# A change to a kernel

A Trainium2 kernel in Tile for eight cores. Each change is traced through the code before it is run; then its result is given, and at the end why.

## The inputs

From the reference program:

~~~python
D_MODEL = 1024
BATCH = 1
SEQ = 1024
DEPTH = 2
CHUNK = 64
HEAD_DIM = 64
N_HEADS = D_MODEL // HEAD_DIM
A_BLOCK = 128
A_GROUP_CH = 128
A_WIDTH = D_MODEL
A_GROUPS = A_WIDTH // A_GROUP_CH
B_HEADS = N_HEADS
IDX_HEADS = 8
IDX_DIM = 64
TOPK_MAX = 256
Q_BLOCK = 128
C_HEADS = N_HEADS
C_KV_HEADS = N_HEADS // 8
WINDOW = 128
WINDOW_CHUNKS = WINDOW // CHUNK
N_BUCKETS = 32
MAX_DISTANCE = 128
D_FF = 4 * D_MODEL
EPS = 1e-6
N_EVEN = (DEPTH + 1) // 2
N_ODD = DEPTH // 2
EVEN_IN_WIDTHS = (A_WIDTH, A_WIDTH, B_HEADS * HEAD_DIM, HEAD_DIM, HEAD_DIM,
                  IDX_HEADS * IDX_DIM, IDX_DIM, IDX_HEADS)
EVEN_OUT_WIDTH = A_WIDTH + B_HEADS * HEAD_DIM
ODD_IN_WIDTH = C_HEADS * HEAD_DIM + 2 * C_KV_HEADS * HEAD_DIM
kernel_name = "hybrid_streaming_gmlp_dsa_swa_block"
_drawn_inputs = setup_float32
def setup_float32(seed: int = 0) -> dict:
    key = jax.random.key(0)
    ks = jax.random.split(key, 16)
    f32 = jnp.float32
    nrm = lambda k, shape, scale: jax.random.normal(k, shape, f32) * scale
    return {
        "x": nrm(ks[0], (BATCH, SEQ, D_MODEL), 1.0),
        "rel_bias": nrm(ks[1], (N_BUCKETS, N_HEADS), 0.5),
        "norm_g": 1.0 + nrm(ks[2], (DEPTH, 4, D_MODEL), 0.05),
        "ffn_w1": nrm(ks[3], (DEPTH, D_MODEL, D_FF), D_MODEL ** -0.5),
        "ffn_w2": nrm(ks[4], (DEPTH, D_FF, D_MODEL), D_FF ** -0.5),
        "ab_w_in": nrm(ks[5], (N_EVEN, D_MODEL, sum(EVEN_IN_WIDTHS)), D_MODEL ** -0.5),
        "ab_w_out": nrm(ks[6], (N_EVEN, EVEN_OUT_WIDTH, D_MODEL), EVEN_OUT_WIDTH ** -0.5),
        "a_w_s": nrm(ks[7], (N_EVEN, A_GROUPS, A_BLOCK, A_BLOCK), A_BLOCK ** -0.5),
        "a_b_s": 1.0 + nrm(ks[8], (N_EVEN, A_GROUPS, A_BLOCK), 0.01),
        "a_ln_g": 1.0 + nrm(ks[9], (N_EVEN, A_WIDTH), 0.05),
        "a_ln_b": nrm(ks[10], (N_EVEN, A_WIDTH), 0.02),
        "c_w_in": nrm(ks[11], (N_ODD, D_MODEL, ODD_IN_WIDTH), D_MODEL ** -0.5),
        "c_w_out": nrm(ks[12], (N_ODD, C_HEADS * HEAD_DIM, D_MODEL), (C_HEADS * HEAD_DIM) ** -0.5),
        "c_sinks": nrm(ks[13], (N_ODD, C_HEADS), 1.0),
    }
def setup_float32(seed=0):
    import zlib
    import numpy as np
    out = dict(_drawn_inputs(seed))
    spreads = {}
    factors = {}
    for name, (base, spread) in spreads.items():
        noise = np.random.default_rng([zlib.crc32(name.encode()), seed]).standard_normal(out[name].shape)
        drawn = base * np.exp(spread * noise) if base else spread * noise
        out[name] = __import__('jax').numpy.asarray(drawn.astype(out[name].dtype))
    for name, factor in factors.items():
        out[name] = (out[name] * factor).astype(out[name].dtype)
    return out
def setup_inputs():
    return {k: jnp.asarray(v).astype(jnp.bfloat16) for k, v in setup_float32(0).items()}
~~~

## The kernel

This version passes the check below.

~~~python
import math
from contextlib import ExitStack
import ml_dtypes
import numpy as np
import concourse.bass as bass
from concourse import mybir
BF = mybir.dt.bfloat16
F32 = mybir.dt.float32
ACT = mybir.ActivationFunctionType
ALU = mybir.AluOpType
AX = mybir.AxisListType
NEG = -30000.0
NEG2 = -65536.0
BIG = -1.0e30
EPS = 1e-6
NIT = 10
DEPTH_DMA = 3
GATE = 13
RG = [list(range(8))]
def input_shard_spec():
    return {"x": (None, ("core_a", "core_b", "hbm"), None)}
def _bucket_onehot():
    rel = np.arange(-255, 128)
    n = np.abs(rel)
    nf = np.maximum(n, 1).astype(np.float32)
    large = 8 + (np.log(nf / np.float32(8)) / np.float32(math.log(16.0)) * np.float32(8)).astype(np.int32)
    large = np.minimum(large, 15)
    b = np.where(rel > 0, 16, 0) + np.where(n < 8, n, large)
    oh = np.zeros((32, 384), np.float32)
    oh[b, np.arange(383)] = 1.0
    oh[15, :383] -= 1.0
    return oh.astype(ml_dtypes.bfloat16)
def kernel(tc, ins, outs):
    nc = tc.nc
    out = outs[0]
    bf = lambda a: np.ascontiguousarray(a).astype(ml_dtypes.bfloat16)
    SYNC = mybir.DependencyInfo(mybir.DependencyClass.Sync, mybir.DependencyReason.DATA)
    c_id = nc.inline_tensor(bf(np.concatenate([np.eye(128), np.eye(128)[::-1]], axis=1)), name="c_id")
    c_oh = nc.inline_tensor(_bucket_onehot(), name="c_oh")
    pm = np.zeros((1, 1792), np.float32)
    pm[:, :896] = BIG
    c_pm = nc.inline_tensor(bf(pm), name="c_pm")
    hm = np.zeros((1, 8 * 64), np.float32)
    hm[:, :64] = NEG
    c_hm = nc.inline_tensor(bf(hm), name="c_hm")
    sel10 = np.zeros((8, 8, 128), np.float32)
    for g in range(8):
        sel10[g, g] = 1.0
    c_sel = nc.inline_tensor(bf(sel10.reshape(8, 1024)), name="c_sel")
    pw = 3.0 ** -np.arange(1, NIT + 2)
    pw = np.concatenate([pw, np.stack([-2 * pw, -pw], axis=1).reshape(-1)]).astype(np.float32)[None]
    c_pw = nc.inline_tensor(pw, name="c_pw")
    vec_d = nc.dram_tensor("vec_d", [16, 384], BF)
    x = ins["x"]
    kpn = lambda w: w.rearrange("(k p) n -> p k n", p=128)
    w3 = kpn(ins["ab_w_in"][0])
    wo3 = kpn(ins["ab_w_out"][0])
    c3 = kpn(ins["c_w_in"][0])
    co3 = kpn(ins["c_w_out"][0])
    ng = ins["norm_g"]
    ET = mybir.EngineType
    es = ExitStack()
    early = ExitStack()
    attn = ExitStack()
    with es, tc.manual_schedule(engines={ET.PE, ET.Activation, ET.DVE, ET.Pool, ET.SP}):
        pool = lambda name, bufs=1, st=es, **k: st.enter_context(tc.sbuf_pool(name=name, bufs=bufs, **k))
        cp = pool("const")
        ap = pool("act")
        wr = pool("wring", 6)
        psA = es.enter_context(tc.psum_pool(name="psA", bufs=2))
        psB = es.enter_context(tc.psum_pool(name="psB", bufs=2))
        psC = es.enter_context(tc.psum_pool(name="psC", bufs=2))
        ep = pool("early", 1, early)
        rings = [wr] * 6
        state = {"n": 0}
        wdmas = []
        def big():
            return psA.tile([128, 1024], F32, name="big")
        def bank(dt=F32):
            return psB.tile([128, 512 if dt == F32 else 1024], dt, name="bank" + ("f" if dt == F32 else "b"), tag="bank")
        def small():
            return psC.tile([128, 512], F32, name="small")
        def wdma(o, i):
            d = nc.sync.dma_start(out=o, in_=i)
            if len(wdmas) >= DEPTH_DMA:
                tc.add_manual_dep(d.ins, wdmas[-DEPTH_DMA].ins.name, SYNC, reason="weight load pacing")
            if state.get("after"):
                state["after"][1] -= 1
                tc.add_manual_dep(d.ins, state["after"][0].ins.name, SYNC, reason="exchange first")
                if not state["after"][1]:
                    state["after"] = None
            wdmas.append(d)
        def load_w(src):
            t = rings[state["n"] % len(rings)].tile([128, 8, 1024], BF, name="w")
            state["n"] += 1
            for k in range(0, 8, 2):
                wdma(t[:, k:k + 2, :], src[:, k:k + 2, :])
            return t
        xt = ap.tile([128, 1024], BF, name="xt")
        nc.sync.dma_start(out=xt[:], in_=x[0])
        mhalf = cp.tile([128, 1], F32, name="mhalf")
        nc.vector.memset(mhalf[:], -0.5)
        junkV = cp.tile([128, 1024], BF, name="junkV")
        nc.vector.memset(junkV[:, 0:256], 0.5)
        warm = cp.tile([128, 1], F32, name="warm")
        nc.scalar.activation(warm[:], mhalf[:], ACT.Gelu)
        ngr = ep.tile([64, 128], BF, name="ngr")
        nc.scalar.dma_start(out=ngr[:], in_=ng.rearrange("l i (k p) -> (l i k) p", p=128))
        idf = cp.tile([128, 256], BF, name="idf")
        nc.sync.dma_start(out=idf[:], in_=c_id[:, :])
        ident, flip = idf[:, 0:128], idf[:, 128:256]
        widx = ep.tile([128, 8, 712], BF, name="widx", tag="widx")
        wdma(widx[:, :, 0:128], w3[:, :, 3072:3200])
        wdma(widx[:, :, 640:712], w3[:, :, 3712:3784])
        wdma(widx[:, :, 128:640], w3[:, :, 3200:3712])
        onesf = cp.tile([128, 128], F32, name="onesf")
        nc.vector.memset(onesf[:], 1.0)
        mine = ep.tile([128, 322], BF, name="mine")
        nc.vector.memset(mine[:, 320:322], 1.0)
        adm = ep.tile([128, 1024], BF, name="adm")
        nc.vector.memset(adm[:, 896:1024], 0.0)
        nc.vector.memset(adm[0:64, 960:1024], BIG)
        NPW = 3 * (NIT + 1)
        pwt = ep.tile([128, NPW], F32, name="pwt")
        nc.gpsimd.dma_start(out=pwt[:], in_=c_pw[0:1, :].to_broadcast([128, NPW]))
        oh = ep.tile([32, 384], BF, name="oh")
        nc.gpsimd.dma_start(out=oh[:], in_=c_oh[:, :])
        rb = ep.tile([32, 16], BF, name="rb")
        nc.gpsimd.dma_start(out=rb[:], in_=ins["rel_bias"][:, :])
        skb = cp.tile([128, 2, 16], BF, name="skb")
        G = ep.tile([128, 15, 322], BF, name="G")
        junkA = cp.tile([128, 1024], BF, name="junkA")
        def col(name, bufs=2, n=1):
            return cp.tile([128, n], F32, name=name, bufs=bufs)
        def rpow(v):
            r = col("rpow", 3)
            nc.gpsimd.tensor_tensor(out=r[:], in0=v, in1=mhalf[:], op=ALU.pow)
            return r
        def meansq(src, name):
            s = col(name)
            n = src.shape[1]
            nc.scalar.activation(junkA[:, 0:n], src, ACT.Square, scale=1.0 / 32.0, accum_out=s[:])
            return s
        def row_scale(r, p):
            dg = ap.tile([128, 128], F32, name="dg")
            nc.vector.tensor_scalar(out=dg[:], in0=ident, scalar1=r[:], scalar2=None, op0=ALU.mult)
            nc.tensor.matmul(p[:, 0:128], lhsT=onesf[:], rhs=dg[:], start=True, stop=True)
            return p
        def keep_warm(n):
            p = bank()
            for _ in range(n):
                nc.tensor.matmul(p[:, 0:256], lhsT=junkV[:, 0:128], rhs=junkV[:, 0:256], start=True, stop=True)
        keep_warm(12)
        ms = meansq(xt[:], "msx")
        vv = col("vv")
        nc.vector.tensor_scalar(out=vv[:], in0=ms[:], scalar1=EPS, scalar2=None, op0=ALU.add)
        gpb = bank(BF)
        nc.tensor.transpose(gpb[:, 0:64], ngr[:], ident[0:64, 0:64])
        gT = cp.tile([128, 64], F32, name="gT")
        nc.vector.tensor_copy(gT[:], gpb[:, 0:64])
        gcol = lambda l, i: gT[:, (l * 4 + i) * 8:(l * 4 + i) * 8 + 8]
        def transpose_half(src, n):
            t = bank(BF)
            for k in range(4):
                nc.tensor.transpose(t[:, k * 128:(k + 1) * 128], src[:, n * 512 + k * 128:n * 512 + (k + 1) * 128], ident)
            return t
        def evac_half(t, dst, n, g, ks=4):
            t3 = t[:, 0:512].rearrange("p (k q) -> p k q", k=4)
            if ks:
                nc.vector.tensor_tensor(out=dst[:, n * 4:n * 4 + ks, :], in0=t3[:, 0:ks, :], in1=g[:, n * 4:n * 4 + ks].unsqueeze(2).to_broadcast([128, ks, 128]), op=ALU.mult)
            for k in range(ks, 4):
                nc.scalar.activation(dst[:, n * 4 + k, :], t3[:, k, :], ACT.Copy, scale=g[:, n * 4 + k:n * 4 + k + 1])
        xT = ap.tile([128, 8, 128], BF, name="xT", bufs=2)
        tt = [transpose_half(xt[:], n) for n in range(2)]
        evac_half(tt[0], xT, 0, gcol(0, 0))
        evac_half(tt[1], xT, 1, gcol(0, 0), 2)
        r0 = rpow(vv[:])
        nc.gpsimd.memset(G[:, 0:7, :], 0.0)
        pk = small()
        for which, c0 in ((0, 0), (1, 640)):
            for half in range(2):
                for k in range(8):
                    nc.tensor.matmul(pk[half * 64:half * 64 + 64, which * 128:which * 128 + 128], lhsT=widx[:, k, c0:c0 + 64], rhs=xT[:, k, :], start=k == 0, stop=k == 7)
        for k in range(8):
            nc.tensor.matmul(pk[:, 256:320], lhsT=xT[:, k, :], rhs=widx[:, k, 64:128], start=k == 0, stop=k == 7)
        rps = row_scale(r0, small())
        rB = ep.tile([128, 128], F32, name="rB0")
        nc.vector.tensor_copy(rB[:], rps[:, 0:128])
        nc.vector.tensor_tensor(out=mine[:, 0:256].rearrange("p (a c) -> p a c", a=2), in0=pk[:, 0:256].rearrange("p (a c) -> p a c", a=2), in1=rB[:].unsqueeze(1).to_broadcast([128, 2, 128]), op=ALU.mult)
        mlast = nc.vector.tensor_scalar(out=mine[:, 256:320], in0=pk[:, 256:320], scalar1=r0[:], scalar2=None, op0=ALU.mult)
        state["after"] = [mlast, DEPTH_DMA]
        with tc.collective(replica_groups=RG, shared_outs=[G[:, 7:15, :]], sems=1) as cc:
            (recv,) = cc.sems
            inc = cc.remote_dma_broadcast_einops(G[:, 7:15, :], mine[:], remote_sem=recv, repeat="R p f -> S p R f")
            cc.wait_inc(recv, inc, acquire=[G[:, 7:15, :]])
        iqT = ep.tile([128, 4, 128], BF, name="iqT")
        ps = small()
        for k in range(8):
            nc.tensor.matmul(ps[:, 0:8], lhsT=xT[:, k, :], rhs=widx[:, k, 704:712], start=k == 0, stop=k == 7)
        iw = ep.tile([128, 8], F32, name="iw")
        nc.vector.tensor_copy(iw[:], ps[:, 0:8])
        diag = ep.tile([128, 8, 128], BF, name="diag")
        for hh in range(8):
            nc.vector.tensor_scalar(out=diag[:, hh, :], in0=ident, scalar1=iw[:, hh:hh + 1], scalar2=None, op0=ALU.mult)
        ps = small()
        for m in range(4):
            for k in range(8):
                nc.tensor.matmul(ps[:, m * 128:(m + 1) * 128], lhsT=widx[:, k, 128 + m * 128:256 + m * 128], rhs=xT[:, k, :], start=k == 0, stop=k == 7)
        keep_warm(12)
        nc.scalar.copy(iqT[:], ps[:].rearrange("p (m q) -> p m q", m=4))
        pid = nc.sync.partition_id()
        nc.sync.dma_start(out=adm[:, 0:896], in_=c_pm[0:1, bass.ds(pid * 128, 896)].to_broadcast([128, 896]))
        hmt = cp.tile([128, 64], BF, name="hmt")
        nc.sync.dma_start(out=hmt[:], in_=c_hm[0:1, bass.ds(pid * 64, 64)].to_broadcast([128, 64]))
        wq_v = load_w(w3[:, :, 1024:2048])
        D = {}
        D["gm"] = gm = ep.tile([128, 5, 1024], BF, name="gm", tag="widx")
        D["ug"], D["vh"], D["sv"] = gm[:, 2, :], gm[:, 3, :], gm[:, 4, :]
        nc.sync.dma_start(out=gm[:, 0, :], in_=ins["a_ln_g"][0:1, :].to_broadcast([128, 1024]))
        nc.sync.dma_start(out=gm[:, 1, :], in_=ins["a_ln_b"][0:1, :].to_broadcast([128, 1024]))
        wq_u = load_w(w3[:, :, 0:1024])
        wq_q = load_w(w3[:, :, 2048:3072])
        pidv = nc.vector.partition_id()
        ikT = ep.tile([128, 8, 128], BF, name="ikT")
        nc.vector.tensor_copy(ikT[:], G[:, bass.ds(pidv, 8), 128:256])
        xnT = ap.tile([128, 8, 128], BF, name="xT", bufs=2)
        nc.gpsimd.tensor_tensor(out=xnT[:], in0=xT[:], in1=rB[:].unsqueeze(1).to_broadcast([128, 8, 128]), op=ALU.mult)
        selt = ep.tile([8, 8, 128], BF, name="selt")
        nc.gpsimd.dma_start(out=selt[:], in_=c_sel.rearrange("a (b c) -> a b c", b=8))
        wsr = ep.tile([128, 8, 128], BF, name="wsr")
        nc.gpsimd.dma_start(out=wsr[:], in_=ins["a_w_s"][0].rearrange("g t s -> t g s"))
        bsr = ep.tile([8, 128], BF, name="bsr")
        nc.gpsimd.dma_start(out=bsr[:], in_=ins["a_b_s"][0])
        nc.gpsimd.dma_start(out=skb[:, 0, :], in_=ins["c_sinks"][0].unsqueeze(0).to_broadcast([128, 16]))
        nc.gpsimd.dma_start(out=skb[:, 1, :], in_=ins["rel_bias"][15].unsqueeze(0).to_broadcast([128, 16]))
        pidg = nc.gpsimd.partition_id()
        kT = ap.tile([128, 2, 8, 128], BF, name="kT")
        nc.gpsimd.memset(kT[64:128, 0], 0.0)
        nc.gpsimd.memset(kT[0:64, 1], 0.0)
        for half in range(2):
            nc.gpsimd.tensor_copy(kT[half * 64:half * 64 + 64, half], G[half * 64:half * 64 + 64, bass.ds(pidg, 8), 0:128])
        Vx = ap.tile([128, 8, 65], BF, name="Vx")
        nc.gpsimd.tensor_copy(Vx[:], G[:, bass.ds(pidg, 8), 256:321])
        scp = [psA.tile([128, 512], F32, name="scp", tag="big") for _ in range(2)]
        rlt = {}
        def iqk(hp):
            rls = [ep.tile([128, 1024], BF, name="rl", bufs=4) for _ in range(2)]
            for n in range(2):
                bs = [bank(), bank()] if n == 0 else [small(), small()]
                for e in range(2):
                    nc.tensor.matmul(bs[e][:], lhsT=iqT[e * 64:e * 64 + 64, hp, :], rhs=ikT[e * 64:e * 64 + 64, n * 4:n * 4 + 4, :], start=True, stop=True)
                nc.scalar.activation(rls[0][:, n * 512:(n + 1) * 512], bs[0][:], ACT.Relu)
                nc.vector.tensor_scalar(out=rls[1][:, n * 512:(n + 1) * 512], in0=bs[1][:], scalar1=0.0, scalar2=None, op0=ALU.max)
            rlt[hp] = rls
        def iacc(hp):
            for n in range(2):
                for e in range(2):
                    hh = hp * 2 + e
                    nc.tensor.matmul(scp[n][:], lhsT=diag[:, hh, :], rhs=rlt[hp][e][:, n * 512:(n + 1) * 512], start=hh == 0, stop=hh == 7)
        iqk(0)
        for hp in range(4):
            if hp < 3:
                iqk(hp + 1)
            iacc(hp)
        mn2 = ep.tile([128, 2], F32, name="mn2")
        mx2 = ep.tile([128, 2], F32, name="mx2")
        mn, mx = (ep.tile([128, 1], F32, name=n_) for n_ in ("mn", "mx"))
        sc = ep.tile([128, 1024], F32, name="sc")
        for n in range(2):
            sl = slice(n * 512, (n + 1) * 512)
            nc.vector.tensor_reduce(out=mn2[:, n:n + 1], in_=scp[n][:], axis=AX.X, op=ALU.min)
            nc.vector.tensor_tensor_reduce(out=sc[:, sl], in0=scp[n][:], in1=adm[:, sl], scale=1.0, scalar=-3.0e38, op0=ALU.add, op1=ALU.max, accum_out=mx2[:, n:n + 1])
        nc.vector.tensor_tensor(out=mn[:], in0=mn2[:, 0:1], in1=mn2[:, 1:2], op=ALU.min)
        nc.vector.tensor_tensor(out=mx[:], in0=mx2[:, 0:1], in1=mx2[:, 1:2], op=ALU.max)
        wd = ep.tile([128, 1], F32, name="wd")
        nc.vector.tensor_tensor(out=wd[:], in0=mx[:], in1=mn[:], op=ALU.subtract)
        ab = ep.tile([128, 1], F32, name="ab")
        nc.vector.scalar_tensor_tensor(out=ab[:], in0=mn[:], scalar=-1.0, in1=mx[:], op0=ALU.mult, op1=ALU.max)
        nc.vector.tensor_scalar(out=ab[:], in0=ab[:], scalar1=1e-5, scalar2=1e-20, op0=ALU.mult, op1=ALU.add)
        nc.vector.scalar_tensor_tensor(out=wd[:], in0=wd[:], scalar=1.001, in1=ab[:], op0=ALU.mult, op1=ALU.add)
        sp = ep.tile([128, NPW], F32, name="sp")
        nc.vector.tensor_scalar(out=sp[:], in0=pwt[:, 0:NPW], scalar1=wd[:], scalar2=None, op0=ALU.mult)
        spn = lambda it: sp[:, NIT + 1 + 2 * it:NIT + 3 + 2 * it]
        nc.vector.tensor_tensor(out=wd[:], in0=mn[:], in1=wd[:], op=ALU.add)
        tt_ = col("tt_", 2, 2)
        nc.vector.tensor_scalar(out=tt_[:], in0=spn(0), scalar1=wd[:], scalar2=None, op0=ALU.add)
        lo, hi = ep.tile([128, 1], F32, name="lo"), ep.tile([128, 1], F32, name="hi")
        def proj(wt):
            p = big()
            for n in range(2):
                for k in range(8):
                    nc.tensor.matmul(p[:, n * 512:(n + 1) * 512], lhsT=xnT[:, k, :], rhs=wt[:, k, n * 512:(n + 1) * 512], start=k == 0, stop=k == 7)
            return p
        def f_bias():
            vps = small()
            nc.tensor.matmul(vps[0:16, 0:384], lhsT=rb[:], rhs=oh[:], start=True, stop=True)
            vec = ep.tile([16, 384], BF, name="vec")
            nc.scalar.copy(vec[:], vps[0:16, 0:384])
            nc.gpsimd.dma_start(out=vec_d[:, :], in_=vec[:])
        def f_bias2():
            D["Bt"] = Bt = cp.tile([128, 16, 256], BF, name="Bt")
            src = bass.AP(tensor=vec_d[:, :].tensor, offset=0, ap=[[1, 128], [384, 16], [1, 256]])
            nc.gpsimd.dma_start(out=Bt[:], in_=src)
        def f_v():
            vp = proj(wq_v)
            D["vg"] = vg = ep.tile([128, 1024], F32, name="vg", tag="f4")
            nc.scalar.activation(vg[:], vp[:], ACT.Gelu)
        def f_v2():
            vg = D["vg"]
            st = ep.tile([128, 2, 6], F32, name="st")
            for n in range(2):
                nc.vector.bn_stats(st[:, n, :], vg[:, n * 512:(n + 1) * 512])
            mv = ep.tile([128, 2], F32, name="mv")
            nc.vector.bn_aggr(mv[:], st[:])
            ve = col("ve")
            nc.vector.tensor_scalar(out=ve[:], in0=mv[:, 1:2], scalar1=EPS, scalar2=None, op0=ALU.add)
            rv = rpow(ve[:])
            nb = col("nb")
            nc.gpsimd.tensor_tensor(out=nb[:], in0=mv[:, 0:1], in1=rv[:], op=ALU.mult)
            nc.gpsimd.tensor_scalar(out=D["vh"], in0=vg[:], scalar1=rv[:], scalar2=nb[:], op0=ALU.mult, op1=ALU.subtract)
        def f_u():
            up = proj(wq_u)
            nc.scalar.activation(D["ug"], up[:], ACT.Gelu)
        def f_ln():
            nc.gpsimd.tensor_tensor(out=D["vh"], in0=D["vh"], in1=D["gm"][:, 0, :], op=ALU.mult)
            nc.gpsimd.tensor_tensor(out=D["vh"], in0=D["vh"], in1=D["gm"][:, 1, :], op=ALU.add)
        def f_ws():
            D["wsT"] = wsT = ep.tile([128, 8, 128], BF, name="wsT")
            tp = bank(BF)
            for g in range(8):
                nc.tensor.transpose(tp[:, g * 128:(g + 1) * 128], wsr[:, g, :], ident)
            nc.scalar.copy(wsT[:], tp[:].rearrange("p (g t) -> p g t", g=8))
            nc.gpsimd.memset(wsT[64:128, :, 0:64], 0.0)
        def f_q():
            D["qT"] = qT = ap.tile([128, 8, 128], BF, name="qT", tag="qT")
            for m2 in range(2):
                ps = small()
                for m in range(4):
                    c0 = (m2 * 4 + m) * 128
                    for k in range(8):
                        nc.tensor.matmul(ps[:, m * 128:(m + 1) * 128], lhsT=wq_q[:, k, c0:c0 + 128], rhs=xnT[:, k, :], start=k == 0, stop=k == 7)
                nc.scalar.activation(qT[:, m2 * 4:m2 * 4 + 4, :], ps[:].rearrange("p (m q) -> p m q", m=4), ACT.Copy, scale=0.125)
        def f_sv():
            svp = big()
            for n in range(2):
                nc.tensor.matmul(svp[:, n * 512:(n + 1) * 512], lhsT=bsr[:], rhs=selt[0:8, n * 4:n * 4 + 4, :], start=True, stop=False)
                for g in range(4):
                    c0 = (n * 4 + g) * 128
                    nc.tensor.matmul(svp[:, c0:c0 + 128], lhsT=D["wsT"][:, n * 4 + g, :], rhs=D["vh"][:, c0:c0 + 128], start=False, stop=g == 3)
            nc.scalar.copy(D["sv"], svp[:])
            nc.gpsimd.tensor_tensor(out=D["sv"], in0=D["sv"], in1=D["ug"], op=ALU.mult)
        def f_aT():
            D["aT"] = aT = ap.tile([128, 8, 128], BF, name="xT", bufs=2)
            for n in range(2):
                t = transpose_half(D["sv"], n)
                nc.scalar.copy(aT[:, n * 4:n * 4 + 4, :], t[:, 0:512].rearrange("p (k q) -> p k q", k=4))
        def f_mixa():
            map_ = [small(), small()]
            for n in range(2):
                for k in range(8):
                    nc.tensor.matmul(map_[n][:], lhsT=D["aT"][:, k, :], rhs=wo_a[:, k, n * 512:(n + 1) * 512], start=k == 0, stop=k == 7)
            D["mixa"] = ap.tile([128, 1024], BF, name="mixa", tag="mixa")
            for n in range(2):
                nc.scalar.copy(D["mixa"][:, n * 512:(n + 1) * 512], map_[n][:])
        gB = cp.tile([128, 4, 1024], BF, name="gB")
        wo_a = load_w(wo3[:, 0:8, :])
        wo_b = load_w(wo3[:, 8:16, :])
        for j in range(4):
            nc.sync.dma_start(out=gB[:, j, :], in_=ng[j // 2, 1 + 2 * (j % 2):2 + 2 * (j % 2), :].to_broadcast([128, 1024]))
        fills = [[f_bias, f_v], [f_v2, f_ws], [f_bias2, f_u], [f_ln], [], [], [], [f_sv], [f_q], [f_aT]]
        for it in range(NIT):
            s = sp[:, it:it + 1]
            last = it == NIT - 1
            c1, c2 = col("c1"), col("c2")
            nc.scalar.activation(junkA[:], sc[:], ACT.Sign, bias=tt_[:, 1:2], scale=-1.0, accum_out=c2[:])
            nc.vector.tensor_scalar(out=junkV[:], in0=sc[:], scalar1=tt_[:, 0:1], scalar2=None, op0=ALU.is_lt, op1=ALU.add, accum_out=c1[:])
            bb_ = col("bb_", 2, 2)
            if last:
                nc.vector.tensor_tensor(out=bb_[:, 0:1], in0=tt_[:, 0:1], in1=s, op=ALU.subtract)
            else:
                nc.vector.tensor_scalar(out=bb_[:], in0=spn(it + 1), scalar1=tt_[:, 0:1], scalar2=None, op0=ALU.add)
            uu, dd = col("uu"), col("dd")
            nc.vector.tensor_scalar(out=uu[:], in0=c1[:], scalar1=768.0, scalar2=None, op0=ALU.is_le)
            nc.vector.scalar_tensor_tensor(out=dd[:], in0=c2[:], scalar=512.0, in1=uu[:], op0=ALU.is_le, op1=ALU.add)
            if last:
                nc.vector.scalar_tensor_tensor(out=lo[:], in0=s, scalar=dd[:], in1=bb_[:, 0:1], op0=ALU.mult, op1=ALU.add)
                nc.vector.tensor_tensor(out=hi[:], in0=lo[:], in1=s, op=ALU.add)
            else:
                tt_ = col("tt_", 2, 2)
                nc.vector.scalar_tensor_tensor(out=tt_[:], in0=s.to_broadcast([128, 2]), scalar=dd[:], in1=bb_[:], op0=ALU.mult, op1=ALU.add)
            for f in fills[it]:
                f()
        qT, Bt = D["qT"], D["Bt"]
        Lt, mlt = {}, {}
        def dsa_qk(hh):
            L = Lt[hh] = big()
            for n in range(2):
                nc.tensor.matmul(L[:, n * 512:(n + 1) * 512], lhsT=qT[:, hh // 2, :], rhs=kT[:, hh % 2, n * 4:n * 4 + 4, :], start=True, stop=n == 0)
            nc.tensor.matmul(L[:, 768:1024], lhsT=flip, rhs=Bt[:, hh, :], start=False, stop=True)
        nsel = ep.tile([128, 1], F32, name="nsel")
        nc.scalar.activation(junkA[:], sc[:], ACT.Sign, bias=hi[:], scale=-1.0, accum_out=nsel[:])
        nc.scalar.activation(warm[:], mhalf[:], ACT.Exp)
        dsa_qk(0)
        dsa_qk(1)
        f_mixa()
        mixa = D["mixa"]
        aa = ep.tile([128, 1024], BF, name="rl", bufs=4)
        nc.vector.tensor_scalar(out=aa[:], in0=sc[:], scalar1=hi[:], scalar2=NEG2, op0=ALU.is_lt, op1=ALU.mult)
        bb = ep.tile([128, 1024], BF, name="rl", bufs=4)
        nc.vector.tensor_scalar(out=bb[:], in0=sc[:], scalar1=lo[:], scalar2=NEG2, op0=ALU.is_lt, op1=ALU.mult)
        pf = ep.tile([128, 1024], F32, name="pf", tag="f4")
        nc.vector.tensor_tensor_scan(out=pf[:], data0=aa[:], data1=bb[:], initial=0.0, op0=ALU.add, op1=ALU.subtract)
        kk = ep.tile([128, 1], F32, name="kk")
        nc.vector.tensor_scalar(out=kk[:], in0=nsel[:], scalar1=-0.5 * NEG2, scalar2=(256 - 512 + 0.25) * -NEG2, op0=ALU.mult, op1=ALU.add)
        madd = ap.tile([128, 1024], BF, name="madd", tag="madd")
        nc.vector.scalar_tensor_tensor(out=madd[:], in0=pf[:], scalar=kk[:], in1=bb[:], op0=ALU.add, op1=ALU.min)
        nc.vector.tensor_tensor(out=madd[:], in0=madd[:], in1=aa[:], op=ALU.max)
        sink = cp.tile([128, 16], F32, name="sink")
        nc.gpsimd.tensor_sub(sink[:], skb[:, 0, :], skb[:, 1, :])
        early.close()
        wr2 = pool("wring2", 2, es, reuse_waits="tile")
        rings[:] = [wr] * 6 + [wr2] * 2
        state["n"] = 5
        at = pool("attn", 2, attn, reuse_waits="tile")
        bo = ap.tile([128, 1024], BF, name="bo")
        bT = ap.tile([128, 8, 128], BF, name="xT", bufs=2)
        Pt, PTt = {}, {}
        def dsa_ml(hh):
            ml = at.tile([128, 1024], F32, name="ml")
            nmx = col("nmx", 4)
            nc.vector.tensor_tensor_reduce(out=ml[:], in0=Lt[hh][:], in1=madd[:], scale=-1.0, scalar=3.0e38, op0=ALU.add, op1=ALU.min, accum_out=nmx[:])
            mlt[hh] = (ml, nmx)
        def dsa_exp(hh):
            ml, nmx = mlt[hh]
            P = Pt[hh] = at.tile([128, 1024], BF, name="P")
            nc.scalar.activation(P[:], ml[:], ACT.Exp, bias=nmx[:], scale=-1.0)
        def dsa_t(hh):
            tp = bank(BF)
            for b in range(8):
                nc.tensor.transpose(tp[:, b * 128:(b + 1) * 128], Pt[hh][:, b * 128:(b + 1) * 128], ident)
            PT = PTt[hh] = at.tile([128, 1024], BF, name="PT")
            if hh % 2 == 0 or hh == 7:
                nc.scalar.copy(PT[:], tp[:])
            else:
                nc.vector.tensor_copy(PT[:], tp[:])
        ovs = {}
        def dsa_pv(hh):
            hq, j = hh // 4, hh % 4
            if j == 0:
                ovs[hq] = small()
            ov = ovs[hq]
            for b in range(8):
                nc.tensor.matmul(ov[:, j * 65:j * 65 + 65], lhsT=PTt[hh][:, b * 128:(b + 1) * 128], rhs=Vx[:, b, :], start=b == 0, stop=b == 7)
            if j == 3:
                o3 = ov[:, 0:260].rearrange("p (j d) -> p j d", j=4)
                rc = col("rc", 2, 4)
                nc.vector.reciprocal(rc[:].unsqueeze(2), o3[:, :, 64:65])
                nc.vector.tensor_tensor(out=bo[:, hq * 256:(hq + 1) * 256].rearrange("p (j d) -> p j d", j=4), in0=o3[:, :, 0:64], in1=rc[:].unsqueeze(2).to_broadcast([128, 4, 64]), op=ALU.mult)
        def dsa_bT(hq):
            tb = bank(BF)
            for k in range(2):
                nc.tensor.transpose(tb[:, k * 128:(k + 1) * 128], bo[:, hq * 256 + k * 128:hq * 256 + (k + 1) * 128], ident)
            nc.scalar.copy(bT[:, hq * 2:hq * 2 + 2, :], tb[:, 0:256].rearrange("p (k q) -> p k q", k=2))
        for hh in range(2):
            dsa_ml(hh)
            dsa_exp(hh)
        for hh in range(16):
            if hh < 14:
                dsa_qk(hh + 2)
                dsa_ml(hh + 2)
            dsa_t(hh)
            if hh < 14:
                dsa_exp(hh + 2)
            if hh % 4 == 3 and hh > 4:
                dsa_bT(hh // 4 - 1)
            if hh:
                dsa_pv(hh - 1)
        mp = [psA.tile([128, 512], F32, name="mph", tag="big") for _ in range(2)]
        def wo_b_part(ks):
            for n in range(2):
                for k in ks:
                    nc.tensor.matmul(mp[n][:], lhsT=bT[:, k, :], rhs=wo_b[:, k, n * 512:(n + 1) * 512], start=False, stop=k == 7)
        for n in range(2):
            nc.tensor.matmul(mp[n][:], lhsT=ident, rhs=mixa[:, n * 512:(n + 1) * 512], start=True, stop=False)
        wo_b_part(range(2))
        dsa_pv(15)
        wo_b_part(range(2, 6))
        dsa_bT(3)
        wo_b_part(range(6, 8))
        attn.close()
        lp = pool("late", 1, es, reuse_waits="tile")
        def post(ps_, gb, extra):
            tg = lp.tile([128, 1024], F32, name="tg", tag="f4", bufs=2)
            a = meansq(ps_[0][:], "pA")
            b = meansq(ps_[1][:], "pB")
            for n in range(2):
                sl = slice(n * 512, (n + 1) * 512)
                nc.vector.tensor_tensor(out=tg[:, sl], in0=ps_[n][:], in1=gb[:, sl], op=ALU.mult)
            vv = col("vv")
            nc.vector.scalar_tensor_tensor(out=vv[:], in0=a[:], scalar=extra, in1=b[:], op0=ALU.add, op1=ALU.add)
            keep_warm(20)
            return tg, rpow(vv[:])
        def residual_T(tg, r, h, g):
            xb = ap.tile([128, 1024], BF, name="xbf")
            dst = ap.tile([128, 8, 128], BF, name="xT", bufs=2)
            tt = []
            for n in range(2):
                sl = slice(n * 512, (n + 1) * 512)
                nc.vector.scalar_tensor_tensor(out=xb[:, sl], in0=tg[:, sl], scalar=r[:], in1=h[:, sl], op0=ALU.mult, op1=ALU.add)
                tt.append(transpose_half(xb[:], n))
            evac_half(tt[0], dst, 0, g)
            evac_half(tt[1], dst, 1, g, 2)
            a, b = meansq(xb[:, 0:512], "mA"), meansq(xb[:, 512:1024], "mB")
            me = col("me")
            nc.vector.scalar_tensor_tensor(out=me[:], in0=a[:], scalar=EPS, in1=b[:], op0=ALU.add, op1=ALU.add)
            h2 = ap.tile([128, 1024], F32, name="h", bufs=2)
            return h2, dst, me
        def residual(h2, tg, r, h):
            nc.vector.scalar_tensor_tensor(out=h2[:], in0=tg[:], scalar=r[:], in1=h[:], op0=ALU.mult, op1=ALU.add)
        def ffn(xT, w1, w2, side=()):
            fp = [small(), small()]
            hts = {}
            def up(j):
                b_ = bank()
                for m in range(4):
                    c0 = (j % 2) * 512 + m * 128
                    for k in range(8):
                        nc.tensor.matmul(b_[:, m * 128:(m + 1) * 128], lhsT=w1[j // 2][:, k, c0:c0 + 128], rhs=xT[:, k, :], start=k == 0, stop=k == 7)
                rl = lp.tile([128, 512], F32, name="frl", tag="f4", bufs=2)
                nc.vector.tensor_scalar(out=rl[:], in0=b_[:], scalar1=0.0, scalar2=None, op0=ALU.max)
                hT = hts[j] = lp.tile([128, 512], BF, name="hT", tag="b2", bufs=4)
                nc.scalar.activation(hT[:], rl[:], ACT.Square)
            def down(j):
                for n in range(2):
                    for m in range(4):
                        kt = j * 4 + m
                        nc.tensor.matmul(fp[n][:], lhsT=hts[j][:, m * 128:(m + 1) * 128], rhs=w2[kt // 8][:, kt % 8, n * 512:(n + 1) * 512], start=kt == 0, stop=kt == 31)
            up(0)
            for j in range(8):
                if j < 7:
                    up(j + 1)
                if j < len(side):
                    side[j]()
                down(j)
            return fp
        def ffn_weights(l):
            w1, w2 = [], []
            for j in range(4):
                w1.append(load_w(kpn(ins["ffn_w1"][l])[:, :, j * 1024:(j + 1) * 1024]))
                w2.append(load_w(kpn(ins["ffn_w2"][l])[:, j * 8:(j + 1) * 8, :]))
            return w1, w2
        def ffn_eps(me):
            e4 = col("e4")
            nc.vector.scalar_tensor_tensor(out=e4[:], in0=me[:], scalar=EPS, in1=me[:], op0=ALU.mult, op1=ALU.mult)
            return e4
        tg, r = post(mp, gB[:, 0, :], EPS)
        w1, w2 = ffn_weights(0)
        h, xT, me = residual_T(tg, r, xt, gcol(0, 2))
        residual(h, tg, r, xt)
        e4 = ffn_eps(me)
        Bc = lp.tile([128, 16, 128], BF, name="Bc")
        nc.gpsimd.tensor_copy(Bc[0:64, :, :], Bt[0:64, :, 128:256])
        nc.gpsimd.tensor_copy(Bc[64:128, :, 0:64], Bt[64:128, :, 128:192])
        nc.gpsimd.tensor_tensor(out=Bc[64:128, :, 64:128], in0=Bt[64:128, :, 64:128], in1=hmt[64:128, :].unsqueeze(1).to_broadcast([64, 16, 64]), op=ALU.add)
        mine2 = lp.tile([128, 258], BF, name="mine2")
        v3 = mine2[:, 128:258].rearrange("p (j d) -> p j d", j=2)
        nc.gpsimd.memset(v3[:, :, 64:65], 1.0)
        G2 = lp.tile([128, 9, 258], BF, name="G2")
        nc.gpsimd.memset(G2[:, 0, :], 0.0)
        fp = ffn(xT, w1, w2)
        wk = ap.tile([128, 8, 128], BF, name="wk", tag="madd")
        wdma(wk[:], c3[:, :, 1024:1152])
        wv = ap.tile([128, 8, 128], BF, name="wv", tag="mixa")
        wdma(wv[:], c3[:, :, 1152:1280])
        wcq = load_w(c3[:, :, 0:1024])
        wco = load_w(co3)
        late_w = len(wdmas)
        w1, w2 = ffn_weights(1)
        late_pieces = wdmas[late_w:]
        tg, r = post(fp, gB[:, 1, :], e4[:])
        hp_ = h
        h, xT, me = residual_T(tg, r, hp_, gcol(1, 0))
        r2 = rpow(me[:])
        pk = small()
        for k in range(8):
            nc.tensor.matmul(pk[:, 0:128], lhsT=wk[:, k, :], rhs=xT[:, k, :], start=k == 0, stop=k == 7)
        for k in range(8):
            nc.tensor.matmul(pk[:, 128:256], lhsT=xT[:, k, :], rhs=wv[:, k, :], start=k == 0, stop=k == 7)
        qT2 = ap.tile([128, 8, 128], BF, name="qT2", tag="qT")
        def q_proj(kv, ps):
            for m in range(4):
                for k in range(8):
                    nc.tensor.matmul(ps[:, m * 128:(m + 1) * 128], lhsT=wcq[:, k, (kv * 4 + m) * 128:(kv * 4 + m + 1) * 128], rhs=xT[:, k, :], start=k == 0, stop=k == 7)
        def q_evac(kv, ps):
            nc.vector.scalar_tensor_tensor(out=qT2[:, kv * 4:kv * 4 + 4, :], in0=ps[:].rearrange("p (m q) -> p m q", m=4), scalar=0.125, in1=rB[:].unsqueeze(1).to_broadcast([128, 4, 128]), op0=ALU.mult, op1=ALU.mult)
        pq = [small(), bank()]
        q_proj(0, pq[0])
        rps = row_scale(r2, bank())
        rB = lp.tile([128, 128], F32, name="rB")
        nc.vector.tensor_copy(rB[:], rps[:, 0:128])
        kdB = lp.tile([128, 2, 128], BF, name="kdB")
        for kv in range(2):
            for half in range(2):
                nc.vector.tensor_tensor(out=kdB[half * 64:half * 64 + 64, kv, :], in0=pk[kv * 64:kv * 64 + 64, 0:128], in1=rB[kv * 64:kv * 64 + 64, :], op=ALU.mult)
        nc.vector.tensor_copy(mine2[:, 0:128].rearrange("p (j c) -> p j c", j=2), kdB[:, :, 64:128])
        mlast = nc.vector.tensor_scalar(out=v3[:, :, 0:64], in0=pk[:, 128:256].rearrange("p (j d) -> p j d", j=2), scalar1=r2[:], scalar2=None, op0=ALU.mult)
        for d in late_pieces[GATE:GATE + DEPTH_DMA]:
            tc.add_manual_dep(d.ins, mlast.ins.name, SYNC, reason="exchange first")
        with tc.collective(replica_groups=RG, shared_outs=[G2[:, 1:9, :]], sems=1) as cc:
            (recv,) = cc.sems
            inc = cc.remote_dma_broadcast_einops(G2[:, 1:9, :], mine2[:], remote_sem=recv, repeat="R p f -> S p R f")
            cc.wait_inc(recv, inc, acquire=[G2[:, 1:9, :]])
        q_proj(1, pq[1])
        q_evac(0, pq[0])
        kdA = lp.tile([128, 2, 128], BF, name="kdA")
        nc.vector.tensor_copy(kdA[:, :, 0:64], kdB[:, :, 0:64])
        Va = lp.tile([128, 130], BF, name="Va")
        nc.gpsimd.tensor_copy(Va[0:64, :], mine2[0:64, 128:258])
        q_evac(1, pq[1])
        Ls = [big(), big()]
        for kv in range(2):
            for par in range(2):
                nc.tensor.matmul(Ls[kv][:, par * 512:(par + 1) * 512], lhsT=flip, rhs=Bc[:, kv * 8 + par:kv * 8 + 8:2, :], start=True, stop=True)
        def swa_qk(kv, c, kk_):
            for j in range(4):
                for par in range(2):
                    o = par * 64
                    nc.tensor.matmul(Ls[kv][c * 64:c * 64 + 64, (par * 4 + j) * 128:(par * 4 + j + 1) * 128], lhsT=qT2[o:o + 64, kv * 4 + j, c * 64:c * 64 + 64], rhs=kk_[o:o + 64, kv, :], start=False, stop=True, skip_group_check=True)
        swa_qk(0, 1, kdB)
        nc.vector.tensor_copy(kdA[:, :, 64:128], G2[:, bass.ds(pidv, 1), 0:128].rearrange("p a (j c) -> p (a j) c", j=2))
        nc.gpsimd.tensor_copy(Va[64:128, :], G2[64:128, bass.ds(pidg, 1), 128:258].rearrange("p a c -> p (a c)"))
        swa_qk(0, 0, kdA)
        swa_qk(1, 1, kdB)
        swa_qk(1, 0, kdA)
        keep_warm(16)
        bo2 = ap.tile([128, 1024], BF, name="bo")
        b4 = bo2[:].rearrange("p (h d) -> p h d", d=64)
        skp = sink[:].rearrange("p (v j a) -> p v a j", v=2, a=2)
        pes, sks = [], []
        for kv in range(2):
            L3 = Ls[kv][:].rearrange("p (j c) -> p j c", j=8)
            sk = skp[:, kv]
            mx8 = col("mx8", 2, 8)
            m24 = mx8[:].rearrange("p (a j) -> p a j", a=2)
            nc.vector.tensor_reduce(out=mx8[:], in_=L3, axis=AX.X, op=ALU.max)
            nc.vector.tensor_tensor(out=m24, in0=m24, in1=sk, op=ALU.max)
            sb = lp.tile([128, 1032], F32, name="sb", tag="f4", bufs=2)
            pe = lp.tile([128, 1032], BF, name="pe", tag="b2", bufs=4)
            pes.append(pe)
            nc.vector.tensor_tensor(out=sb[:, 0:1024].rearrange("p (j c) -> p j c", j=8), in0=L3, in1=mx8[:].unsqueeze(2).to_broadcast([128, 8, 128]), op=ALU.subtract)
            nc.vector.tensor_tensor(out=sb[:, 1024:1032].rearrange("p (a j) -> p a j", a=2), in0=sk, in1=m24, op=ALU.subtract)
            if kv == 0:
                nc.scalar.activation(pe[:], sb[:], ACT.Exp)
        bT = ap.tile([128, 8, 128], BF, name="xT", bufs=2)
        for kv in range(2):
            pe = pes[kv]
            if kv == 1:
                nc.scalar.activation(pe[:], sb[:], ACT.Exp)
            tp = bank(BF)
            for j in range(8):
                nc.tensor.transpose(tp[:, j * 128:(j + 1) * 128], pe[:, j * 128:(j + 1) * 128], ident)
            keep_warm(6)
            PT = lp.tile([128, 1024], BF, name="PT2", tag="b2", bufs=4)
            nc.scalar.copy(PT[:, 0:512], tp[:, 0:512])
            if kv == 0:
                nc.scalar.copy(PT[:, 512:1024], tp[:, 512:1024])
            else:
                nc.vector.tensor_copy(PT[:, 512:1024], tp[:, 512:1024])
            for par in range(2):
                ov = small()
                for j in range(4):
                    c0 = (par * 4 + j) * 128
                    nc.tensor.matmul(ov[0:64, j * 65:(j + 1) * 65], lhsT=PT[:, c0:c0 + 64], rhs=Va[:, kv * 65:kv * 65 + 65], start=True, stop=True)
                    nc.tensor.matmul(ov[64:128, j * 65:(j + 1) * 65], lhsT=PT[:, c0 + 64:c0 + 128], rhs=mine2[:, 128 + kv * 65:193 + kv * 65], start=True, stop=True)
                o3 = ov[:, 0:260].rearrange("p (j d) -> p j d", j=4)
                den = col("den", 2, 4)
                nc.vector.tensor_tensor(out=den[:].unsqueeze(2), in0=o3[:, :, 64:65], in1=pe[:, 1024 + par * 4:1028 + par * 4].unsqueeze(2), op=ALU.add)
                nc.vector.reciprocal(den[:], den[:])
                nc.vector.tensor_tensor(out=b4[:, kv * 8 + par:kv * 8 + 8:2, :], in0=o3[:, :, 0:64], in1=den[:].unsqueeze(2).to_broadcast([128, 4, 64]), op=ALU.mult)
            keep_warm(6)
        residual(h, tg, r, hp_)
        for kv in range(2):
            t = transpose_half(bo2[:], kv)
            t3 = t[:, 0:512].rearrange("p (k q) -> p k q", k=4)
            if kv == 0:
                nc.scalar.copy(bT[:, 0:4, :], t3)
            else:
                nc.vector.tensor_copy(bT[:, 4:8, :], t3)
        mp = [small(), small()]
        for n in range(2):
            for k in range(8):
                nc.tensor.matmul(mp[n][:], lhsT=bT[:, k, :], rhs=wco[:, k, n * 512:(n + 1) * 512], start=k == 0, stop=k == 7)
        tg, r = post(mp, gB[:, 2, :], EPS)
        hp_ = h
        h, xT, me = residual_T(tg, r, hp_, gcol(1, 2))
        residual(h, tg, r, hp_)
        e4 = ffn_eps(me)
        fp = ffn(xT, w1, w2)
        tg, r = post(fp, gB[:, 3, :], e4[:])
        ho = ap.tile([128, 1024], BF, name="xbf")
        nc.vector.scalar_tensor_tensor(out=ho[:], in0=tg[:], scalar=r[:], in1=h[:], op0=ALU.mult, op1=ALU.add)
        every = wr.tile([128, 8, 1024], BF, name="w")
        with tc.collective(replica_groups=RG, shared_outs=[every[:]], sems=1) as cc:
            (recv,) = cc.sems
            inc = cc.remote_dma_broadcast_einops(every[:], ho[:], remote_sem=recv, repeat="R p f -> S p R f")
            cc.wait_inc(recv, inc, acquire=[every[:]])
        nc.sync.dma_start(out=out[0].rearrange("(r p) f -> p r f", p=128), in_=every[:])
~~~

## The check

Each version is built for the chip and then run in the instruction-level simulator with its race detector on. The run must end, and the outputs must be finite and agree with the reference within bounds. A version can fail by a data race, a semaphore race, a deadlock, NaN or inf, wrong values, a read of memory that it has not written, or a refusal by the build. The simulator fills memory that was never written with NaN and refuses most reads of bytes that still belong to an earlier tile. Tile gives a tile its slot at its first write; tiles of one tag take their slots in the order in which the code first writes them, while other ready work may be reordered; a deadlock over slots is found when the kernel is built.

## Change 1, to the kernel above

~~~diff
--- before.py
+++ after.py
@@ -4,6 +4,8 @@
 import numpy as np
 import concourse.bass as bass
 from concourse import mybir
+from concourse.libnrt import PhysicalAddress
+from concourse.replica_groups import get_dma_mask_from_physical, logical_to_physical_core_id
 BF = mybir.dt.bfloat16
 F32 = mybir.dt.float32
 ACT = mybir.ActivationFunctionType
@@ -698,10 +700,26 @@
         fp = ffn(xT, w1, w2)
         tg, r = post(fp, gB[:, 3, :], e4[:])
         ho = ap.tile([128, 1024], BF, name="xbf")
-        nc.vector.scalar_tensor_tensor(out=ho[:], in0=tg[:], scalar=r[:], in1=h[:], op0=ALU.mult, op1=ALU.add)
         every = wr.tile([128, 8, 1024], BF, name="w")
-        with tc.collective(replica_groups=RG, shared_outs=[every[:]], sems=1) as cc:
-            (recv,) = cc.sems
-            inc = cc.remote_dma_broadcast_einops(every[:], ho[:], remote_sem=recv, repeat="R p f -> S p R f")
-            cc.wait_inc(recv, inc, acquire=[every[:]])
-        nc.sync.dma_start(out=out[0].rearrange("(r p) f -> p r f", p=128), in_=every[:])
+        o3 = out[0].rearrange("(r p) f -> p r f", p=128)
+        for n in range(2):
+            sl = slice(n * 512, (n + 1) * 512)
+            nc.vector.scalar_tensor_tensor(out=ho[:, sl], in0=tg[:, sl], scalar=r[:], in1=h[:, sl], op0=ALU.mult, op1=ALU.add)
+        with tc.collective(replica_groups=RG, shared_outs=[every[:]], sems=2) as cc:
+            for arm in tc.SwitchCoreId([ET.Pool], n=128):
+                rank = arm.logical % 8
+                phys = lambda r_: logical_to_physical_core_id(arm.logical - rank + r_, arm.node_id_4)
+                to = PhysicalAddress.from_phys(phys(0), node_id=arm.node_id_4)
+                masks = [get_dma_mask_from_physical(phys(r_), phys(0)) for r_ in range(1, 8)]
+                for n in range(2):
+                    sl = slice(n * 512, (n + 1) * 512)
+                    if rank:
+                        cc.remote_dma(every[:, rank, sl], ho[:, sl], remote_sem=cc.sems[n], pid=to.pnc, routing_id=to.rid, dma_engine_mask=masks[rank - 1])
+                if not rank:
+                    cc.wait_entry_barrier(synchronizes=[every[:]])
+                    for n in range(2):
+                        cc.wait_inc(cc.sems[n], sum(bin(m).count("1") for m in masks), acquire=[every[:, :, n * 512:(n + 1) * 512]])
+        nc.sync.dma_start(out=o3[:, 0, :], in_=ho[:])
+        for n in range(2):
+            sl = slice(n * 512, (n + 1) * 512)
+            nc.sync.dma_start(out=o3[:, 1:8, sl], in_=every[:, 1:8, sl])
~~~

### Trace

1. The hunks, in order.
   - Imports: `PhysicalAddress`, `get_dma_mask_from_physical` and `logical_to_physical_core_id` are added. No buffer is touched.
   - The single `scalar_tensor_tensor` into `ho` becomes two halves of 512 columns.
   - `every` keeps its tag `w` in `wr` and its shape [128, 8, 1024].
   - The name `o3` is rebound to a view of `out[0]`.
   - The broadcast with one semaphore becomes a switch on Pool with 128 arms and two semaphores. Ranks 1 to 7 send two column halves to rank 0, and rank 0 waits.
   - The single output DMA becomes three: `o3[:, 0, :]` from `ho`, and two halves of `o3[:, 1:8, sl]` from `every`.

2. The two halves of `ho`. For n=0, `sl` is 0:512; for n=1 it is 512:1024. Inputs are `tg[:, sl]`, `r[:]` and `h[:, sl]`. `tg` and `r` come from `post(fp, gB[:, 3, :], e4[:])`, and `h` from the last `residual(h, tg, r, hp_)`. Both halves run on VectorE from SBUF tiles starting at partition 0, so the quadrants are equal. Together they cover all 1024 columns, the bytes of the old instruction. This closes.

3. Does rebinding `o3` harm an earlier reader? The earlier `o3` names are PSUM views: one local to `dsa_pv`, one in the windowed attention loop. The latter's last use is the product into `b4`, before this point. `dsa_pv` assigns its own local. No closure reads the outer name later. Shapes: `out[0]` is [1024, 1024], so `o3` is [128, 8, 1024]; `o3[:, 0, :]` is [128, 1024], equal to `ho`, and `o3[:, 1:8, sl]` is [128, 7, 512], equal to `every[:, 1:8, sl]`.

4. Space. `every` has the same tag and size as before (8 × 1024 × 2 = 16384 bytes per partition), and no tile is added. The growth is zero.

5. The send, run by hand. Rank 1 sends `ho[:, 0:512]` to `every[:, 1, 0:512]` of rank 0 on `cc.sems[0]`, then the other half on `cc.sems[1]`, with `masks[0]`. Rank 4 writes `every[:, 4, ...]` with `masks[3]`; rank 7 writes `every[:, 7, ...]` with `masks[6]`. The destinations are disjoint by rank and by half. Each pair is [128, 512] bf16 on both sides.

6. Can the count be met early? `masks` has seven entries, for r_ = 1 to 7, and each sender uses its own. Rank 0 waits on `cc.sems[n]` for `sum(bin(m).count("1") for m in masks)`, the sum over all seven senders. The Trainium skill's DMA page has each participating engine post a +1 after its own data has landed, and says only the full count means all data has landed. If a masked remote DMA posts one per mask bit, the wait is met only when all seven have landed. Each half has its own semaphore, so increments of half 1 cannot fill the wait of half 0. How `remote_dma` maps its mask to increments is not printed; nothing printed contradicts this count.

7. Can a sender overwrite rank 0's slot while an older weight tile is read there? `every` takes a slot of `wr`, whose earlier tile served the FFN. Rank 0 issues `cc.wait_entry_barrier(synchronizes=[every[:]])`, and `shared_outs=[every[:]]` names the tile. The sender's half of that barrier lies inside the collective and is not printed. Rank 0 sends nothing, and it is the rank that names the barrier. No missing wait is visible here.

8. Rank 0's output. Row block 0 comes from `ho`, written locally by the two vector instructions. Blocks 1 to 7 come from `every[:, 1:8, sl]`, which the seven remote writes fill in both halves; the `acquire` ranges cover those columns. Block 0 of `every` is never written on rank 0, and `1:8` leaves it out. Rank 0 writes the full, correct result.

9. Ranks 1 to 7: who writes their `every`? The removed broadcast filled `every` on all eight cores, and its `cc.wait_inc(recv, inc, acquire=[every[:]])` held the output DMA on each. Now the only destination is `pid=to.pnc`, with `to` built from `phys(0)`. On rank 3 the arm issues two remote DMAs out and no wait. No DMA, memset or engine instruction puts a byte into rank 3's own `every`.

10. Do those ranks read it? The loop `nc.sync.dma_start(out=o3[:, 1:8, sl], in_=every[:, 1:8, sl])` stands outside the switch, so every core executes it. On rank 3 it reads 7 × 512 columns, twice, of an unwritten tile. The slot was used by `load_w` earlier: six `wr` slots rotate, and the second FFN's weights came through them. The bytes are therefore not virgin NaN; they belong to an earlier tile `w`. The check refuses most reads of bytes that still belong to an earlier tile.

11. Could something close this? `shared_outs=[every[:]]` may make Tile count `every` as written and assign it the slot on every core, so the build has no cause to object. That gives ownership in the schedule, yet moves no bytes on ranks 1 to 7. Whether the simulator takes the claim as the hand-over of the bytes is not printed. If it does, those cores store stale weights in their `out`, with their own rows in block 0; that matters only if outputs other than rank 0's are compared.

12. Deadlock on the switch? Readiness apart, ranks 1 to 7 wait for nothing from rank 0, and rank 0 waits only for their data. The output DMAs follow. No cycle appears in the printed lines.

13. Weighing. Rank 0's path holds together: counts, halves and acquired ranges agree. The fault met first is the read of `every[:, 1:8, sl]` on the seven cores that receive nothing; that read occurs on every schedule. Wrong values on those cores would come after it. The forecast is a refused read of another tile's bytes, with real doubt because the collective's claim on `every` could satisfy the simulator and rank 0's output is right.

Verdict before the run: it reads memory that it has not written, or goes out of bounds (chance of passing: 42 in 100).

### Result

The version read memory that it had not written, or went out of bounds.

~~~text
concourse.bass_interp.WorkerFailure: Worker process crashed during simulation: 2 (exit code 1), 3 (exit code 1), 4 (exit code 1), 5 (exit code 1), 6 (exit code 1), 7 (exit code 1), 8 (exit code 1)
Worker 2 raised RuntimeError: Attempt to read data for sbuf tensor w_2659 (id: 331) accessed memory that's potentially conflicting with
- w_1793 (line 96, id: 258)
(The other workers' errors are in this exception's `raised`, and on stderr.)
~~~

## Trying a fix

Step 10 found this fault. The workers named are 2 to 8, likely ranks 1 to 7; worker 2 read `w_2659`, likely `every`, over bytes of the earlier `w_1793`. Only rank 0 receives rows, so a repair must keep the two reads of `every` inside its arm.

~~~diff
--- before.py
+++ after.py
@@ -720,6 +720,6 @@
                     for n in range(2):
                         cc.wait_inc(cc.sems[n], sum(bin(m).count("1") for m in masks), acquire=[every[:, :, n * 512:(n + 1) * 512]])
+                    for n in range(2):
+                        sl = slice(n * 512, (n + 1) * 512)
+                        nc.gpsimd.dma_start(out=o3[:, 1:8, sl], in_=every[:, 1:8, sl])
         nc.sync.dma_start(out=o3[:, 0, :], in_=ho[:])
-        for n in range(2):
-            sl = slice(n * 512, (n + 1) * 512)
-            nc.sync.dma_start(out=o3[:, 1:8, sl], in_=every[:, 1:8, sl])
~~~

No core but rank 0 reads `every` any more. In rank 0's arm each half waits for that arm's own count, and the DMA is issued from Pool, the engine the switch runs on. No buffer is added. The risks are a build that refuses an ordinary DMA inside the arm, and a comparison that covers the outputs of ranks 1 to 7, whose rows 128 to 1023 stay unwritten. The second weighs most. Chance of passing: 62 in 100.

The patched version passed the check.

The run confirms that rank 0's path builds and completes with both output DMAs inside its arm; the patched version was not run on a chip. It cures the fault: no core reads bytes that nobody sent it. "a repair must keep the two reads of `every` inside its arm" is too strong, since sends to all cores would also supply the bytes. Blocks 1 to 7 of `out` on ranks 1 to 7 now stay unwritten; change 1 had already stopped the right rows from reaching those cores.

## Why change 1 failed

The rule is that the simulator refuses most reads of a tile's bytes that were not written on that core for that tile and still belong to an earlier tile; it comes from the check's own statement and the refusal confirms it. Before the change the broadcast filled `every` on all eight cores, and the `acquire` of `cc.wait_inc` made each core's output DMA wait for it. The pass suggests that only rank 0's output is compared.

On a chip the failing version would run and store stale weights on those seven cores, while rank 0's result, by the printed lines, would be whole (not run). So mainly the checker objects.

The trace in hindsight. The forecast was right. Steps 9 and 10 decided it.

Step 6 speaks of the wait as "met only when all seven have landed", and the number stands: seven masks summed for each half. Step 12 is loose in "rank 0 waits only for their data": `cc.wait_inc` by default holds no engine, and it is rank 0's later accesses to the acquired columns, here its output DMAs from `every`, that wait; its finding of no cycle is unaffected, and the patched version ran to its end with the same sends and waits.

Step 7 rested on the unprinted sender side of the barrier, and step 6 on the unprinted mapping from mask to increments.

The result settles step 11: the claim in `shared_outs=[every[:]]` does not hand over the bytes.

To carry over. When a broadcast to all cores becomes a send to one, check on each other core every read of the destination that it still executes, in its own arm or outside the switch, and name who writes those bytes there.
